# A change to a kernel

A Trainium2 kernel in Tile. Each change is traced through the code before it is run; then its result is given, and at the end why.

## The inputs

From the reference program:

~~~python
D_MODEL = 1024
BATCH = 1
SEQ = 1024
DEPTH = 2
HEAD_DIM = 64
N_A_LAYERS = DEPTH // 2
N_B_LAYERS = DEPTH - N_A_LAYERS
MAIN_W = (3 * D_MODEL) // 4
DIFF_HEADS = MAIN_W // (2 * HEAD_DIM)
DIFF_W = DIFF_HEADS * 2 * HEAD_DIM
SB_HEADS = MAIN_W // HEAD_DIM
SB_W = SB_HEADS * HEAD_DIM
MEM_HEADS = 4
MEM_LEN = 256
MEM_W = D_MODEL - MAIN_W
MEM_HEAD_DIM = MEM_W // MEM_HEADS
MIX_W = DIFF_W + MEM_W
A_IN = 3 * DIFF_W + MEM_W + MIX_W
B_IN = SB_W + MEM_W + MIX_W
ROPE_DIM = HEAD_DIM // 4
ROPE_THETA = 500000.0
BLOCK = 128
EPS = 1e-6
kernel_name = "yoco_diffattn_stickbreak_memory_hybrid"
_drawn_inputs = setup_inputs
def setup_inputs(seed: int = 0) -> dict:
    key = jax.random.key(seed)
    ks = jax.random.split(key, 24)
    nrm = lambda k, shape: jax.random.normal(k, shape, jnp.float32)
    gain = lambda k, shape: 1.0 + 0.02 * nrm(k, shape)
    s_in = D_MODEL ** -0.5
    return {
        "x": nrm(ks[0], (BATCH, SEQ, D_MODEL)),
        "mem": nrm(ks[1], (BATCH, MEM_LEN, D_MODEL)),
        "positions": jnp.broadcast_to(jnp.arange(SEQ, dtype=jnp.int32), (BATCH, SEQ)),
        "a_norm": gain(ks[2], (N_A_LAYERS, D_MODEL)),
        "a_w_in": nrm(ks[3], (N_A_LAYERS, D_MODEL, A_IN)) * s_in,
        "a_q_norm": gain(ks[4], (N_A_LAYERS, HEAD_DIM)),
        "a_k_norm": gain(ks[5], (N_A_LAYERS, HEAD_DIM)),
        "a_lambda_q1": 0.1 * nrm(ks[6], (N_A_LAYERS, HEAD_DIM)),
        "a_lambda_k1": 0.1 * nrm(ks[7], (N_A_LAYERS, HEAD_DIM)),
        "a_lambda_q2": 0.1 * nrm(ks[8], (N_A_LAYERS, HEAD_DIM)),
        "a_lambda_k2": 0.1 * nrm(ks[9], (N_A_LAYERS, HEAD_DIM)),
        "a_subln": gain(ks[10], (N_A_LAYERS, 2 * HEAD_DIM)),
        "a_w_out": nrm(ks[11], (N_A_LAYERS, MIX_W, D_MODEL)) * (MIX_W ** -0.5),
        "kv_norm": gain(ks[12], (D_MODEL,)),
        "w_kv_shared": nrm(ks[13], (D_MODEL, 2 * SB_W)) * s_in,
        "b_norm": gain(ks[14], (N_B_LAYERS, D_MODEL)),
        "b_w_in": nrm(ks[15], (N_B_LAYERS, D_MODEL, B_IN)) * s_in,
        "b_w_out": nrm(ks[16], (N_B_LAYERS, MIX_W, D_MODEL)) * (MIX_W ** -0.5),
        "mem_norm": gain(ks[17], (DEPTH, D_MODEL)),
        "mem_w_kv": nrm(ks[18], (DEPTH, D_MODEL, 2 * MEM_W)) * s_in,
        "mem_q_norm": gain(ks[19], (DEPTH, MEM_HEAD_DIM)),
        "mem_k_norm": gain(ks[20], (DEPTH, MEM_HEAD_DIM)),
    }
def setup_inputs(seed=0):
    import zlib
    import numpy as np
    out = dict(_drawn_inputs(seed))
    spreads = {}
    factors = {'a_norm': 3.328,
     'a_q_norm': 7.348,
     'a_k_norm': 6.316,
     'a_lambda_q1': 5.236,
     'a_lambda_k2': 8.0,
     'a_subln': 6.139,
     'kv_norm': 8.0,
     'b_norm': 8.0,
     'mem_norm': 8.0,
     'mem_q_norm': 8.0,
     'mem_k_norm': 8.0}
    for name, (base, spread) in spreads.items():
        noise = np.random.default_rng([zlib.crc32(name.encode()), seed]).standard_normal(out[name].shape)
        drawn = base * np.exp(spread * noise) if base else spread * noise
        out[name] = __import__('jax').numpy.asarray(drawn.astype(out[name].dtype))
    for name, factor in factors.items():
        out[name] = (out[name] * factor).astype(out[name].dtype)
    return out
~~~

## The kernel

This version passes the check below. Parts that the changes do not touch are left out, as marked.

~~~python
from contextlib import ExitStack
import concourse.bass as bass
import concourse.tile as tile
from concourse import mybir
from concourse._compat import with_exitstack
from concourse.masks import make_identity
F32 = mybir.dt.float32
F32R = mybir.dt.float32r
BF16 = mybir.dt.bfloat16
AF = mybir.ActivationFunctionType
ALU = mybir.AluOpType
AX = mybir.AxisListType
PSUM = bass.MemoryType.PSUM
EPS = 1e-6
# ... lines 15 to 17 left out
NH = 6
TWO_PI = 6.283185307179586476925286766559
GA, GKV, GB, GM, GS = 0, 8, 16, 24, 40
# ... lines 21 to 23 left out
    for _ in range(n):
# ... lines 25 to 32 left out
def trunk(ctx: ExitStack, tc: tile.TileContext, xT, memT, pos, gains, vecs, wA, wAm, wAg, wAo,
          wB, wBm, wBg, wBo, wM, invf, out):
    nc = tc.nc
    P = 128
    V, S, G, T = nc.vector, nc.scalar, nc.gpsimd, nc.tensor
    cst = ctx.enter_context(tc.tile_pool(name="cst", bufs=1))
    hp = ctx.enter_context(tc.tile_pool(name="hp", bufs=2))
    wp = ctx.enter_context(tc.tile_pool(name="wp", bufs=11))
    rawp = ctx.enter_context(tc.tile_pool(name="rawp", bufs=4))
    kp = ctx.enter_context(tc.tile_pool(name="kp", bufs=3))
    vp = ctx.enter_context(tc.tile_pool(name="vp", bufs=3))
    qp = ctx.enter_context(tc.tile_pool(name="qp", bufs=4))
    ep = ctx.enter_context(tc.tile_pool(name="ep", bufs=4))
    wtp = ctx.enter_context(tc.tile_pool(name="wtp", bufs=2))
    wk = ctx.enter_context(tc.tile_pool(name="wk", bufs=2))
    sm = ctx.enter_context(tc.tile_pool(name="sm", bufs=4))
    slp = ctx.enter_context(tc.tile_pool(name="slp", bufs=5))
    drp = ctx.enter_context(tc.tile_pool(name="drp", bufs=1, space=bass.MemoryType.DRAM))
    psc = ctx.enter_context(tc.tile_pool(name="psc", bufs=3, space=PSUM))
# ... lines 52 to 58 stand in the diff
    identR = cst.tile([P, P], F32R, name="identR")
    V.tensor_copy(identR, ident0)
# ... lines 61 to 63 left out
    G.affine_select(out=maskA[:, 384:], in_=maskA[:, 384:], pattern=[[-1, P]], compare_op=ALU.is_ge, fill=NEG,
                    base=0, channel_multiplier=1)
# ... lines 66 to 73 left out
    gn = cst.tile([P, 41], F32, name="gn")
# ... lines 75 to 77 left out
    def tt(eng, out_, a, b, op):
        eng.tensor_tensor(out_, a, b, op)
    def urgent(off=HP):
        return tc.high_priority(offset=off)
    def rsqrt_pool(t, n):
        with urgent():
            G.tensor_tensor(t, t, mhalf[:, :n], ALU.pow)
# ... lines 85 to 91 stand in the diff
                S.activation(w[:, 0, a:b], raw[:, a:b], AF.Copy, scale=g)
                V.scalar_tensor_tensor(w[:, 1, a:b], raw[:, a:b], g, w[:, 0, a:b].bitcast(F32),
                                       ALU.mult, ALU.subtract)
# ... lines 95 to 103 left out
    def load_packed(src, gbase=None, way="pool"):
        ws = []
        flat = src.rearrange("p k m -> p (k m)")
        for i, k0 in enumerate((0, 3, 6)):
            n = min(3, 8 - k0)
            gc = ()
            if gbase is not None:
# ... lines 111 to 116 stand in the diff
    def squares(a, x, k, eng=None):
        t = a[:, 1 if k else 0, :]
# ... lines 119 to 121 left out
    def load_x(src, c, gbase, l, hs, parts, st=None):
        st = {} if st is None else st
# ... lines 124 to 129 left out
            xs = pool.tile([P, m, 512], F32, name="xs", tag="wT" if pool is wtp else "e")
# ... lines 131 to 151 left out
        def rows():
            t = ptr.tile([P, 512], F32, name="rows", tag="tr")
            for b in range(4):
                T.matmul(t[:, b * P:(b + 1) * P], r[:, b:b + 1].broadcast_to([P, P]), identF,
                         start=True, stop=True)
            S.copy(rb[:, c * 512:(c + 1) * 512], t)
# ... lines 158 to 163 stand in the diff
    def stick_mask():
        m = keep["m"] = cst.tile([P, 1024], BF16, name="stick", tag="tab")
        G.memset(m, 0.0)
        G.affine_select(out=m[:, 896:], in_=m[:, 896:], pattern=[[-1, P]], compare_op=ALU.is_gt, fill=1.0,
                        base=0, channel_multiplier=1)
# ... lines 169 to 195 left out
        S.activation(cs, ra, AF.Sin, scale=-1.0, bias=hpi)
# ... lines 197 to 211 left out
        lv = ep.tile([P, 6, 64], F32, name="lv", tag="e")
# ... lines 213 to 222 left out
        return wk.tile([P, 4, 4, 64], F32R, name="nat", tag="nat", bufs=3)
# ... lines 224 to 226 left out
        sq = wk.tile([P, 256], F32, name="sq", tag="sq")
        S.activation(sq, ps[:, :256], AF.Square, scale=0.125)
        ss = sm.tile([P, 4], F32, name="ss", tag="ss")
        V.tensor_reduce(ss, sq.rearrange("p (g d) -> p g d", d=64), AX.X, ALU.add)
        return ss
    def head_rs(ps, er, ss=None):
        ss = head_sums(ps) if ss is None else ss
        V.tensor_scalar(ss, ss, er, None, ALU.add)
        rsqrt_pool(ss, 4)
        return ss
    def split4(A3, scale=None, eng=None):
        nat = new_nat()
        hi, lo = nat[:, :, 0:2, :], nat[:, :, 2, :]
        twice = A3.unsqueeze(2).broadcast_to([P, 4, 2, 64])
        one = nat[:, :, 1, :].bitcast(F32)
        if scale is None:
            S.copy(hi, twice)
            tt(eng or G, lo, A3, one, ALU.subtract)
        else:
            S.activation(hi, twice, AF.Copy, scale=scale)
            V.scalar_tensor_tensor(lo, A3, scale, one, ALU.mult, ALU.subtract)
        return nat
# ... lines 249 to 262 left out
    C512, C384, C256 = 648, 489, 327
# ... lines 264 to 276 left out
    def merge(main, fill):
        for _, f in mixed(main, fill):
            f()
    def mm3(o, a, b, first, last):
        T.matmul(o, a[0], b[0], start=first, stop=False)
        T.matmul(o, a[0], b[1], start=False, stop=False)
        T.matmul(o, a[1], b[0], start=False, stop=last)
    def P_chunks(u, b, hs):
        st = {}
        def go(kt):
# ... lines 287 to 294 stand in the diff
        return [(c, lambda kt=kt: go(kt)) for kt in range(8)]
    def first_P(u, hs):
        st = []
        def go(kt):
            if kt == 0:
                st.extend(psc.tile([P, 512], F32, name="pq0", tag="sc") for _ in range(3))
                st.append(ptr.tile([P, 512], F32, name="pq0", tag="tr"))
            for b in range(4):
                h, tok, w = hs[0], slice(b * P, (b + 1) * P), u.ws[kt]
                mm3(st[b][:, :u.n], (h[:, 0, kt, tok], h[:, 1, kt, tok]), (w[:, 0, :u.n], w[:, 1, :u.n]),
                    kt == 0, kt == 7)
        def ev(b):
            u.evac(b, st[b], ss[b])
        ss = {}
        def sums(b):
            ss[b] = head_sums(st[b])
        return ([(4 * C384, lambda kt=kt: go(kt)) for kt in range(8)],
                *([(0, lambda b=b, f=f: f(b)) for b in range(4)] for f in (sums, ev)))
    silu = {}
    def gate_chunks(l, t, wf, hs, c, split=False):
        st = {}
        def go(kt):
            if kt == 0:
                st["ps"] = ppj.tile([P, 512], F32, name="pg", tag="pj")
            f, h, ps = wf[t], hs[c], st["ps"]
            mm3(ps, (f(0, kt), f(1, kt)), (h[:, 0, kt, :], h[:, 1, kt, :]), kt == 0, kt == 7)
            if kt == 7 and not split:
                evac()
        def evac():
# ... lines 324 to 345 stand in the diff
    def T_chunks(u, b):
        def keys():
            t = turn_k(u.nat[b], 2)
            o = (b % 4) * P
            with urgent():
                S.copy(u.k[b // 4][:, :, o:o + P], t)
        def queries():
            u.q[b] = turn_q(u.nat.pop(b), 0)
        return [(150, keys), (280, queries)]
    def pieces_of(b):
        L = (b + 1) * P
# ... lines 357 to 367 stand in the diff
    def to_wT(w, nk, wT, qo, k0=0):
        t = ptr.tile([P, 512], F32, name="tw", tag="tr")
# ... lines 370 to 372 left out
        hi = wT[:, 0, k0:k0 + nk, qo:qo + P]
# ... lines 374 to 379 left out
        cc = b // 2
        ng = (2 * cc + 2 + 3) // 4
        def go(g):
            if b % 2 == 0 and g == 0:
                u.wT = new_wT(ng)
                k = 2 * cc + 1
                G.memset(u.wT[k // 4][:, :, k % 4, 0:P].bitcast(F32), 0.0)
            n = min(4, b + 1 - 4 * g)
            to_wT(u.w[key][:, g * 512:g * 512 + n * P], n, u.wT[g], (b % 2) * P)
            if g == (b + 4) // 4 - 1:
                u.w.pop(key)
        return [(109 * min(4, b + 1 - 4 * g), lambda g=g: go(g)) for g in range((b + 4) // 4)]
    def store_y(l, t, c, y):
        nc.sync.dma_start(y_dr[l][c // 2, t, :, (c % 2) * 256:(c % 2) * 256 + 256], y)
# ... lines 394 to 396 left out
            splits[(l, c)] = hp.tile([P, 2, 8, 512], F32R, name="yh", tag="h")
        return splits[(l, c)]
    def halves(l, t, c, P0, P1):
        tmp = wk.tile([P, 256], F32, name="tmp", tag="tmp")
        y = wk.tile([P, 256], F32, name="y", tag="y")
        S.copy(tmp[0:64, :], P0[64:128, :])
        S.copy(tmp[64:128, :], P1[0:64, :])
# ... lines 404 to 409 stand in the diff
        tt(G, yh[:, 1, t, o], y, yh[:, 0, t, o].bitcast(F32), ALU.subtract)
    rmem = cst.tile([P, 2], F32, name="rmem")
    ermem = cst.tile([P, 2], F32, name="ermem")
    class MemUnit:
# ... lines 414 to 417 left out
        def kv_products(self, banks):
# ... lines 419 to 423 left out
                    st["ps"] = [pool.tile([P, 512], F32, name="pm", tag=tag) for _ in range(2)]
                    if l == 0:
                        st["acc"] = wk.tile([P, 256], F32, name="accm", tag="y")
                x = rawp.tile([P, 384], F32, name="raw", tag="raw")[:, :256]
# ... lines 428 to 447 left out
            def take():
                if l == 0:
                    ms = ptr.tile([P, 512], F32, name="ms", tag="tr")
                    for b in range(2):
                        T.matmul(ms[:, b:b + 1], st["acc"][:, b * P:(b + 1) * P], onesD, start=True, stop=True)
                    V.tensor_scalar(rmem, ms[:, :2], EPS, None, ALU.add)
                    V.tensor_scalar(ermem, rmem, EPS, None, ALU.mult)
                    rsqrt_pool(rmem, 2)
                self.kv = []
                for mb in range(2):
# ... lines 458 to 465 stand in the diff
            st = {}
            def stats():
                self.km = kp.tile([P, 4, 256], F32R, name="km", tag="k")
                self.vm = vp.tile([P, 2, 4, 2, 64], F32R, name="vm", tag="v")
# ... lines 470 to 478 stand in the diff
                    tt(V, A3, A3, vb[:, 3 + 2 * l, :].unsqueeze(1).broadcast_to([P, 4, 64]), ALU.mult)
                    tt(V, A3, A3, rs[:, :4].unsqueeze(2).broadcast_to([P, 4, 64]), ALU.mult)
# ... lines 481 to 487 left out
            def turn(mb, i):
                ta = turn_k(st["t", mb], 2 * i)
                S.copy(self.km[:, 2 * i:2 * i + 2, mb * P:mb * P + P], ta)
            return ([(0, stats)],
                    [[(0, lambda mb=mb: prep(mb)) for mb in range(2)],
# ... lines 493 to 499 stand in the diff
               vb[:, 2 + 2 * l, :].unsqueeze(1).broadcast_to([P, 4, 64]), ALU.mult)
            tt(V, A3, A3, rs[:, :4].unsqueeze(2).broadcast_to([P, 4, 64]), ALU.mult)
            self.nat[b] = split4(A3)
        def T(self, b):
            def go(i):
                if i == 0:
                    self.q[b] = []
                self.q[b].append(turn_q(self.nat[b], 2 * i))
                if i == 1:
                    self.nat.pop(b)
            return [(280, lambda i=i: go(i)) for i in range(2)]
# ... lines 511 to 516 left out
                sc = psc.tile([P, 512], F32, name="sc", tag="sc")
# ... lines 518 to 538 left out
            def go(i):
                if b % 2 == 0 and i == 0:
                    self.wT = new_wT(2)
                to_wT(self.w[b][:, i * 512:(i + 1) * 512], 4, self.wT[i], (b % 2) * P)
                if i == 1:
                    self.w.pop(b)
# ... lines 545 to 556 left out
    class DiffUnit:
        n = 384
# ... lines 559 to 564 stand in the diff
                self.v.append(vp.tile([P, 4, 2, P], F32R, name="v", tag="v"))
            r = r_t[0][:, b:b + 1]
            rs = head_rs(ps, er_t[0][:, b:b + 1], ss)
            A = wk.tile([P, 256], F32, name="A", tag="A")
            B = wk.tile([P, 64], F32, name="B", tag="B", bufs=1)
# ... lines 570 to 588 left out
        def T(self, b):
            return T_chunks(self, b)
# ... lines 591 to 631 left out
        def W(self, b):
# ... lines 633 to 655 left out
                sp = ptr.tile([P, 512], F32, name="st", tag="tr")
# ... lines 657 to 662 left out
            def fin2():
                bc = ptr.tile([P, 512], F32, name="bc", tag="tr")
                for j in range(2):
                    T.matmul(bc[:, j * P:(j + 1) * P], st["rr"][:, j:j + 1].broadcast_to([P, P]), identF,
                             start=True, stop=True)
                y = st["og"]
# ... lines 669 to 691 stand in the diff
            ps = pieces_of(b)
            st = {}
            def go(i):
# ... lines 695 to 705 left out
                with urgent():
                    G.affine_select(out=be[:, L - P:L], in_=be[:, L - P:L], pattern=[[-1, P]],
                                    compare_op=ALU.is_gt, fill=0.0, base=0, channel_multiplier=1)
                V.tensor_tensor_scan(u[:, 0:L][:, ::-1], u[:, 0:L][:, ::-1],
# ... lines 710 to 717 stand in the diff
            cc = b // 2
            r = causal_wT(self, b, bc)
            if b % 2 == 0:
                return r, [], []
            def av(k0, k1):
# ... lines 723 to 736 left out
                tmp = self.avt
                lo, hi = (slice(0, 64), slice(64, 128))
                d, s_ = (lo, hi) if c == 0 else (hi, lo)
                S.copy(tmp[d, :], o[s_, :])
# ... lines 741 to 773 stand in the diff
                        st["a"] = kp.tile([P, 2, 512], F32, name="accs", tag="k")
                    squares(st["a"], res, m)
                    if m % 2:
# ... lines 777 to 805 stand in the diff
            t = 6 if u is mem else u.h
# ... lines 807 to 858 stand in the diff
        pieces1, stats1 = load_x(xT[1], 1, GA, 0, hs0, ((4, wtp), (2, ep), (2, ep)))
        u.ws = []
# ... lines 861 to 870 left out
        for kt in range(8):
            if kt == 2:
                r.append((0, rope_tables))
            if kt in (0, 1, 2, 4):
                r.append(pieces[(0, 1, 2, 4).index(kt)])
# ... lines 876 to 887 stand in the diff
            for u, a in ss.get(n - lag, []):
                r, av, fin = u.W(a)
                ws.append(r)
                avs.append(av)
                nf += fin
            sc = [u.S(a) for u, a in ss.get(n, [])]
            T_ = ts.get(n, [])
            flat = lambda x: [z for y in x for z in y]
            if l == 0:
                sc = flat(sc)
                ws, avs = flat(ws), flat(avs)
                if n >= 48:
                    main += fins[:1] + ws + sc[:2] + avs + fins[1:] + sc[2:] + T_
# ... lines 901 to 907 stand in the diff
                main += flat(order)
            fins = nf
            merge(main, fills.get(n, []) + tail.get(n, []))
        for _, f in fins:
            f()
    x1_st = {}
    hs0, hs1 = [None, None], [None, None]
    mems = [MemUnit(0), MemUnit(1)]
    NS = 8 * (NH + 1)
    def ends(l, wo):
        load0, go0 = out_proj(l, 0, wo)
        load1, go1 = out_proj(l, 1, wo)
        tail = {NS - 5: load0, NS - 3: go0[0:6] + go0[8:14], NS - 2: go0[6:8] + go0[14:24],
# ... lines 921 to 939 stand in the diff
    c = np.ascontiguousarray
# ... lines 941 to 947 stand in the diff
    a["memT"] = c(kt(f["mem"][0].T))
    a["pos"] = c(f["positions"][0].reshape(8, 128).T)
# ... lines 950 to 955 left out
    heads = []
    for h in range(6):
        s = [w[:, o + k * 384 + h * 64:o + k * 384 + h * 64 + 64] for o in (0, 768) for k in (0, 1)]
        heads.append(kt(np.concatenate(s + [w[:, 1536 + h * 128:1536 + h * 128 + 128]], axis=1)))
    a["wA"] = c(np.stack(heads))
    a["wAm"] = c(kt(w[:, 2304:2560]))
# ... lines 962 to 972 stand in the diff
    a["wM"] = c(np.stack([kt(f["mem_w_kv"][l]) for l in range(2)]))
    a["invf"] = (np.float32(500000.0) ** (-np.arange(0, 16, 2, dtype=np.float32) / np.float32(16))).astype(np.float32)
    return a
_INS = ["xT", "memT", "pos", "gains", "vecs", "wA", "wAm", "wAg", "wAo", "wB", "wBm", "wBg", "wBo", "wM", "invf"]
def kernel(**inputs):
# ... lines 978 to 985 left out
    for name in _INS:
        a = lay[name]
        arrays[f"in_{name}_dram"] = a
        args.append(nc.dram_tensor(f"in_{name}_dram", a.shape, _mybir.dt.from_np(a.dtype), kind="ExternalInput").ap())
    args.append(nc.dram_tensor("out_0_dram", (2, 8, 128, 512), _mybir.dt.from_np(_np.dtype("float32")), kind="ExternalOutput").ap())
# ... lines 991 to 996 left out
~~~

## The check

Each version is built for the chip and then run in the instruction-level simulator with its race detector on. The run must end, and the outputs must be finite and agree with the reference within bounds. A version can fail by a data race, a semaphore race, a deadlock, NaN or inf, wrong values, a read of memory that it has not written, or a refusal by the build. The simulator fills memory that was never written with NaN and refuses most reads of bytes that still belong to an earlier tile. Tile gives a tile its slot at its first write; tiles of one tag take their slots in the order in which the code first writes them, while other ready work may be reordered; a deadlock over slots is found when the kernel is built.

## Change 1, to the kernel above

~~~diff
--- before.py
+++ after.py
@@ -52,7 +52,7 @@
     ppj = ctx.enter_context(tc.tile_pool(name="ppj", bufs=2, space=PSUM))
     ptr = ctx.enter_context(tc.tile_pool(name="ptr", bufs=3, space=PSUM))
     y_dr = [drp.tile([2, 8, P, 512], F32, name=f"y_dr{l}") for l in range(2)]
-    kv_dr = drp.tile([P, 2, 512], F32, name="kv_dr")
+    v_dr = [[drp.tile([P, 4, 256], F32, name=f"v_dr{h}{c}") for c in range(2)] for h in range(NH)]
     x1_dr = drp.tile([2, P, 8, 512], F32, name="x1_dr")
     ident0 = ep.tile([P, P], F32, name="ident0", tag="e")
     make_identity(nc, ident0)
@@ -85,7 +85,10 @@
     def load_w(src, n, gcols=(), way="pool", raw=None):
         if raw is None:
             raw = rawp.tile([P, 384], F32, name="raw", tag="raw")
-            nc.sync.dma_start(raw[:, :n], src)
+            if len(src.shape) == 3:
+                nc.sync.dma_start(raw[:, :n].rearrange("p (k m) -> p k m", m=P), src)
+            else:
+                nc.sync.dma_start(raw[:, :n], src)
         w = wp.tile([P, 2, 384], F32R, name="w", tag="w")
         if way == "vector" and gcols:
             for a, b, g in gcols:
@@ -111,6 +114,50 @@
                 gc = [(j * P, (j + 1) * P, gn[:, gbase + k0 + j:gbase + k0 + j + 1]) for j in range(n)]
             ws.append(load_w(flat[:, k0 * P:(k0 + n) * P], n * P, gc, way))
         return lambda part, kt: ws[kt // 3][:, part, (kt % 3) * P:(kt % 3 + 1) * P]
+    def load_turned(ws, i, src, gbase, way="act"):
+        k0, n = 3 * i, min(3, 8 - 3 * i)
+        if way == "vector":
+            gc = [(j * P, (j + 1) * P, gn[:, gbase + k0 + j:gbase + k0 + j + 1]) for j in range(n)]
+            ws[i] = load_w(src[:, k0:k0 + n, :], n * P, gc, way)
+            return
+        raw = rawp.tile([P, 384], F32, name="raw", tag="raw")[:, :n * P]
+        r3 = raw.rearrange("p (k m) -> p k m", k=n)
+        nc.sync.dma_start(r3, src[:, k0:k0 + n, :])
+        tt(G, r3, r3, gn[:, gbase + k0:gbase + k0 + n].unsqueeze(2).broadcast_to([P, n, P]), ALU.mult)
+        w = ws[i] = wp.tile([P, 2, 384], F32R, name="w", tag="w")
+        S.copy(w[:, 0, :n * P], raw)
+        tt(G, w[:, 1, :n * P], raw, w[:, 0, :n * P].bitcast(F32), ALU.subtract)
+    def of_turned(ws):
+        return lambda part, kt: ws[kt // 3][:, part, (kt % 3) * P:(kt % 3 + 1) * P]
+    def load_flat(ws, kt, src, gbase, st, way="act", last=None):
+        raw = rawp.tile([P, 384], F32, name="raw", tag="raw")[:, :256]
+        if len(src.shape) == 3:
+            nc.sync.dma_start(raw.rearrange("p (j m) -> p j m", j=2), src.rearrange("j p m -> p j m"))
+        else:
+            nc.sync.dma_start(raw, src)
+        def new():
+            return wp.tile([P, 768], F32R, name="wf", tag="w")
+        j = kt % 3
+        if kt < 6:
+            if j < 2:
+                st[j] = new()
+            hi, lo = (st[j][:, 0:256], st[j][:, 256:512]) if j < 2 else (st[0][:, 512:768], st[1][:, 512:768])
+        elif last is None:
+            f = new()
+            hi, lo = f[:, 0:256], f[:, 256:512]
+        else:
+            if kt == 6:
+                st["x"] = last.tile([P, 2, 2, 256], F32R, name="wx", tag="v")
+            hi, lo = st["x"][:, kt - 6, 0, :], st["x"][:, kt - 6, 1, :]
+        g = gn[:, gbase + kt:gbase + kt + 1]
+        if way == "vector":
+            S.activation(hi, raw, AF.Copy, scale=g)
+            V.scalar_tensor_tensor(lo, raw, g, hi.bitcast(F32), ALU.mult, ALU.subtract)
+        else:
+            G.tensor_scalar(raw, raw, g, 0.0, ALU.mult, ALU.add)
+            S.copy(hi, raw)
+            tt(G, lo, raw, hi.bitcast(F32), ALU.subtract)
+        ws[kt] = (hi, lo)
     r_t = [cst.tile([P, 8], F32, name=f"r_t{l}") for l in range(2)]
     er_t = [cst.tile([P, 8], F32, name=f"er_t{l}") for l in range(2)]
     rb = cst.tile([P, 1024], F32, name="rb")
@@ -158,6 +205,21 @@
         k0s = [sum(m for m, _ in parts[:i]) for i in range(len(parts))]
         return ([(0, lambda a=(k0, m, pool): piece(*a)) for k0, (m, pool) in zip(k0s, parts)],
                 [(40, norms), (880, rows)])
+    def load_h(src, c, hs, st):
+        _, ((_, norms), (_, rows)) = load_x(src, c, None, 1, hs, ((2, ep),) * 4, st)
+        xs = [None] * 4
+        def load(i):
+            xs[i] = ep.tile([P, 2, 512], F32, name="xs", tag="e")
+            nc.sync.dma_start(xs[i], src[:, 2 * i:2 * i + 2, :])
+        def piece(kt):
+            if kt == 0:
+                hs[c] = hp.tile([P, 2, 8, 512], F32R, name="h", tag="h")
+            x, h = xs[kt // 2][:, kt % 2, :], hs[c]
+            tt(G if kt % 2 else V, x, x, rb[:, c * 512:(c + 1) * 512], ALU.mult)
+            S.copy(h[:, 0, kt, :], x)
+            tt(V, h[:, 1, kt, :], x, h[:, 0, kt, :].bitcast(F32), ALU.subtract)
+        return ([(0, lambda i=i: load(i)) for i in range(4)], [(40, norms)], [(880, rows)],
+                [(0, lambda kt=kt: piece(kt)) for kt in range(8)])
     rope = cst.tile([P, 2, 8, 2, 16], F32, name="rope", tag="tab")
     cg, sg = rope[:, 0], rope[:, 1]
     keep = {}
@@ -287,8 +349,8 @@
             if kt == 0:
                 st["ps"] = ppj.tile([P, 512], F32, name="pq", tag="pj")
             h, tok, w = hs[b // 4], slice((b % 4) * P, (b % 4 + 1) * P), u.ws[kt]
-            mm3(st["ps"][:, :u.n], (h[:, 0, kt, tok], h[:, 1, kt, tok]), (w[:, 0, :u.n], w[:, 1, :u.n]),
-                kt == 0, kt == 7)
+            w = w if isinstance(w, tuple) else (w[:, 0, :u.n], w[:, 1, :u.n])
+            mm3(st["ps"][:, :u.n], (h[:, 0, kt, tok], h[:, 1, kt, tok]), w, kt == 0, kt == 7)
             if kt == 7:
                 u.evac(b, st["ps"])
         c = C384 if u.n == 384 else C256
@@ -324,22 +386,24 @@
             ps = st["ps"]
             tok = slice(c * 512, c * 512 + 512)
             sl = silu[(l, t, c)] = slp.tile([P, 512], F32, name="sl", tag="sl")
+            if l == 1 and t < NH:
+                S.activation(sl, ps, AF.Sigmoid)
+                tt(V, sl, sl, ps, ALU.mult)
+                return
             if l == 0:
                 tt(V, sl, ps, rb[:, tok], ALU.mult)
-                for o in (0, 256):
-                    g = sl[:, o:o + 256]
-                    a = wk.tile([P, 256], F32, name="ga", tag="tmp")
-                    e = wk.tile([P, 256], F32, name="ge", tag="tmp")
-                    S.activation(a, g, AF.Abs)
-                    G.tensor_scalar(e, g, 0.0, None, ALU.min)
-                    S.activation(a, a, AF.Tanh, scale=0.5)
-                    S.activation(e, e, AF.Exp)
-                    V.scalar_tensor_tensor(e, a, 1.0, e, ALU.add, ALU.mult)
-                    V.scalar_tensor_tensor(g, e, 0.5, g, ALU.mult, ALU.mult)
             else:
-                tt(V, sl, ps, rb[:, tok], ALU.mult)
-                S.activation(ps, sl, AF.Sigmoid)
-                tt(V, sl, sl, ps, ALU.mult)
+                S.copy(sl, ps)
+            for o in (0, 256):
+                g = sl[:, o:o + 256]
+                a = wk.tile([P, 256], F32, name="ga", tag="tmp")
+                e = wk.tile([P, 256], F32, name="ge", tag="tmp")
+                S.activation(a, g, AF.Abs)
+                G.tensor_scalar(e, g, 0.0, None, ALU.min)
+                S.activation(a, a, AF.Tanh, scale=0.5)
+                S.activation(e, e, AF.Exp)
+                V.scalar_tensor_tensor(e, a, 1.0, e, ALU.add, ALU.mult)
+                V.scalar_tensor_tensor(g, e, 0.5, g, ALU.mult, ALU.mult)
         return [(C512, lambda kt=kt: go(kt)) for kt in range(8)] + ([(0, evac)] if split else [])
     def silu_cols(l, t, c):
         return silu[(l, t, c // 2)][:, c % 2 * 256:c % 2 * 256 + 256]
@@ -357,11 +421,11 @@
         return [(o, min(512, L - o)) for o in range(0, L, 512)]
     def scores(u, c, b, i):
         o, n = pieces_of(b)[i]
-        q, k = u.q[b], u.k[i]
+        (qh, ql), k = u.stacks(b, c), u.k[i]
         sc = psc.tile([P, 512], F32, name="sc", tag="sc")
         m = max(n, 256)
-        T.matmul(sc[:, :m], q[:, 2 * c, :], k[:, c, :m], start=True, stop=False)
-        T.matmul(sc[:, :m], q[:, 2 * c + 1, :], k[:, c, :m], start=False, stop=True)
+        T.matmul(sc[:, :m], qh, k[:, c, :m], start=True, stop=False)
+        T.matmul(sc[:, :m], ql, k[:, c, :m], start=False, stop=True)
         return sc[:, :n]
     def scores_cost(n):
         return 2 * 0.4245 * max(n, 256) + 30
@@ -404,6 +468,11 @@
         tt(V, y[0:64, :], P0[0:64, :], tmp[0:64, :], ALU.add)
         tt(V, y[64:128, :], P1[64:128, :], tmp[64:128, :], ALU.add)
         tt(G, y, y, silu_cols(l, t, c), ALU.mult)
+        if l == 0:
+            split_y(l, t, c, y)
+        else:
+            store_y(l, t, c, y)
+    def split_y(l, t, c, y):
         yh = y_split(l, c // 2)
         o = slice(c % 2 * 256, c % 2 * 256 + 256)
         S.copy(yh[:, 0, t, o], y)
@@ -458,8 +527,6 @@
                     raw = slp.tile([P, 512], F32, name="kvp", tag="sl")
                     S.copy(raw, st["ps"][mb])
                     self.kv.append(raw)
-                    if l == 1:
-                        nc.sync.dma_start(kv_dr[:, mb], raw)
             return [(4 * C256, lambda kt=kt: go(kt)) for kt in range(8)] + [(20, take)]
         def kv_chunks(self):
             l = self.l
@@ -470,9 +537,6 @@
                 st["nat"] = []
                 for mb in range(2):
                     ps = self.kv[mb]
-                    if l == 1:
-                        ps = slp.tile([P, 512], F32, name="kvm", tag="sl")
-                        nc.sync.dma_start(ps, kv_dr[:, mb])
                     r = rmem[:, mb:mb + 1]
                     rs = head_rs(ps, ermem[:, mb:mb + 1])
                     A3 = ps[:, :256].rearrange("p (g d) -> p g d", d=64)
@@ -493,7 +557,7 @@
                      [(140, lambda mb=mb, i=i: turn(mb, i)) for mb in range(2) for i in range(2)]])
         def evac(self, b, ps):
             l = self.l
-            rs = head_rs(ps, er_t[l][:, b:b + 1])
+            rs = head_rs(ps, er_t[0][:, b:b + 1] if l == 0 else EPS)
             A = wk.tile([P, 256], F32, name="A", tag="A")
             A3 = A.rearrange("p (g d) -> p g d", d=64)
             tt(V, A3, ps[:, :256].rearrange("p (g d) -> p g d", d=64),
@@ -559,6 +623,8 @@
         def __init__(self, h):
             self.h = h
             self.k, self.v, self.nat, self.q, self.w, self.l2 = [], [], {}, {}, {}, {}
+        def stacks(self, b, c):
+            return self.q[b][:, 2 * c, :], self.q[b][:, 2 * c + 1, :]
         def evac(self, b, ps, ss=None):
             if b % 4 == 0:
                 self.k.append(kp.tile([P, 2, 512], F32R, name="k", tag="k"))
@@ -669,23 +735,46 @@
                 V.scalar_tensor_tensor(y, y, 1.0 - LAMBDA_INIT, bc[:, :256], ALU.mult, ALU.mult)
                 store_y(0, self.h, c, y)
             return (r, [(654, lambda k=k: av(k, k + 2)) for k in range(0, b + 1, 2)], [(20, fin1), (440, fin2)])
+    def turned_chunks(name, ws, c, take):
+        st = {}
+        def go(kt):
+            if kt == 0:
+                st["ps"] = ppj.tile([P, 512], F32, name=name, tag="pj")
+            f, h = of_turned(ws), hs1[c]
+            mm3(st["ps"], (f(0, kt), f(1, kt)), (h[:, 0, kt, :], h[:, 1, kt, :]), kt == 0, kt == 7)
+            if kt == 7:
+                take(st["ps"])
+        return [(C512, lambda kt=kt: go(kt)) for kt in range(8)]
+    zeroed = []
+    LOW, HIGH = slice(0, 64), slice(64, 128)
     class StickUnit:
-        n = 384
         def __init__(self, h):
             self.h = h
-            self.k, self.v, self.nat, self.q, self.w = [], [], {}, {}, {}
-        def evac(self, b, ps):
-            if b % 4 == 0:
-                self.k.append(kp.tile([P, 2, 512], F32R, name="k", tag="k"))
-                self.v.append(vp.tile([P, 4, 4, 64], F32R, name="v", tag="v"))
-            r = r_t[1][:, b:b + 1]
-            self.nat[b] = split4(ps[:, :256].rearrange("p (g d) -> p g d", d=64), r)
-            v = self.v[b // 4][:, b % 4, :, :]
-            pv = ps[:, 256:384].rearrange("p (c d) -> p c d", c=2)
-            S.activation(v[:, 0:4:3, :], pv, AF.Copy, scale=r)
-            V.scalar_tensor_tensor(v[:, 1:3, :], pv, r, v[:, 0:4:3, :].bitcast(F32), ALU.mult, ALU.subtract)
-        def T(self, b):
-            return T_chunks(self, b)
+            self.k, self.v, self.q, self.w = [None, None], [None, None], {}, {}
+        def stacks(self, b, c):
+            hi, lo = self.q[b // 4]
+            tok = slice((b % 4) * P, (b % 4 + 1) * P)
+            return hi[c][:, tok], lo[:, c, tok]
+        def take_q(self, c, ps):
+            hi = [qp.tile([P, 512], F32R, name="qh", tag="q") for _ in range(2)]
+            lo = wk.tile([P, 2, 512], F32R, name="ql", tag="nat", bufs=3)
+            if len(zeroed) < 3:
+                zeroed.append(lo)
+                G.memset(lo[HIGH, 0, :].bitcast(F32), 0.0)
+                G.memset(lo[LOW, 1, :].bitcast(F32), 0.0)
+            for i, d in enumerate((LOW, HIGH)):
+                S.copy(hi[i][d, :], ps[d, :])
+                tt(V, lo[d, i, :], ps[d, :], hi[i][d, :].bitcast(F32), ALU.subtract)
+                S.copy(hi[i][(HIGH, LOW)[i], :], ps[d, :])
+            self.q[c] = hi, lo
+        def take_k(self, c, ps):
+            k = self.k[c] = kp.tile([P, 2, 512], F32R, name="k", tag="k")
+            for i, d in enumerate((LOW, HIGH)):
+                S.copy(k[d, i, :], ps[d, :])
+                tt(V, k[(HIGH, LOW)[i], i, :], ps[d, :], k[d, i, :].bitcast(F32), ALU.subtract)
+        def load_v(self, c):
+            self.v[c] = vp.tile([P, 4, 4, 64], F32R, name="v", tag="v")
+            nc.sync.dma_start(self.v[c].rearrange("p b g d -> p b (g d)").bitcast(F32), v_dr[self.h][c])
         def S(self, bc):
             b, c = bc
             L = (b + 1) * P
@@ -710,8 +799,6 @@
                                      keep["m"][:, 1024 - L:1024][:, ::-1], 1.0, ALU.mult, ALU.max)
                 tt(V, be[:, :L], be[:, :L], u[:, 1:L + 1], ALU.mult)
                 self.w[bc] = be
-                if c == 1:
-                    self.q.pop(b)
             return [(scores_cost(n), lambda i=i: go(i)) for i, (o, n) in enumerate(ps)]
         def W(self, bc):
             b, c = bc
@@ -741,33 +828,57 @@
                 tt(V, self.y[d, :], o[d, :], tmp[d, :], ALU.add)
                 if c == 1:
                     tt(G, self.y, self.y, silu_cols(1, self.h, cc), ALU.mult)
-                    store_y(1, self.h, cc, self.y)
+                    (split_y if self.h == NH - 1 else store_y)(1, self.h, cc, self.y)
             return r, [(436, lambda k=k: av(k, k + 2)) for k in range(0, b + 1, 2)], []
+    def value_chunks(p, ws, b):
+        st = {}
+        def go(kt):
+            if kt == 0:
+                st["ps"] = ppj.tile([P, 512], F32, name="pv", tag="pj")
+            h, tok = hs1[b // 4], slice((b % 4) * P, (b % 4 + 1) * P)
+            ps = st["ps"]
+            mm3(ps[:, :256], (h[:, 0, kt, tok], h[:, 1, kt, tok]), ws[kt], kt == 0, kt == 7)
+            if kt < 7:
+                return
+            for i, tag in enumerate(("sq", "A")):
+                v = wk.tile([P, 4, 64], F32R, name="vs", tag=tag)
+                pv = ps[:, 128 * i:128 * i + 128].rearrange("p (c d) -> p c d", c=2)
+                S.copy(v[:, 0:4:3, :], pv)
+                tt(V, v[:, 1:3, :], pv, v[:, 0:4:3, :].bitcast(F32), ALU.subtract)
+                nc.sync.dma_start(v_dr[2 * p + i][b // 4][:, b % 4, :], v.rearrange("p g d -> p (g d)").bitcast(F32))
+        return [(C256, lambda kt=kt: go(kt)) for kt in range(8)]
     def out_proj(l, c, wo):
         st = {}
         x1_st[c] = st
         def load(t):
             yh = y_split(l, c)
+            if l == 1:
+                ys = wp.tile([P, 512], F32, name="ys", tag="w")
+                nc.sync.dma_start(ys, y_dr[l][c, t])
+                S.copy(yh[:, 0, t, :], ys)
+                tt(G, yh[:, 1, t, :], ys, yh[:, 0, t, :].bitcast(F32), ALU.subtract)
+                return
             ys = vp.tile([P, 2, 512], F32, name="ys", tag="v")
             nc.sync.dma_start(ys, y_dr[l][c, t:t + 2].rearrange("t p n -> p t n"))
-            if l == 0:
-                for j in range(2):
-                    G.tensor_scalar(yh[:, 0, t + j, :], ys[:, j, :], 1.0, 0.0, ALU.mult, ALU.add)
-                    tt(G, yh[:, 1, t + j, :], ys[:, j, :], yh[:, 0, t + j, :].bitcast(F32), ALU.subtract)
-            else:
-                S.copy(yh[:, 0, t:t + 2, :], ys)
-                tt(V, yh[:, 1, t:t + 2, :], ys, yh[:, 0, t:t + 2, :].bitcast(F32), ALU.subtract)
+            for j in range(2):
+                G.tensor_scalar(yh[:, 0, t + j, :], ys[:, j, :], 1.0, 0.0, ALU.mult, ALU.add)
+                tt(G, yh[:, 1, t + j, :], ys[:, j, :], yh[:, 0, t + j, :].bitcast(F32), ALU.subtract)
+        order = tuple(range(8)) if l == 0 else (0, 1, 2, 3, 4, 6, 7, 5)
         def go(m, i):
             if i == 0:
                 st["f", m] = load_packed(wo[m], way="act" if m < 2 else "vector")
                 st["ps", m] = ppj.tile([P, 512], F32, name="po", tag="pj")
-                if m % 2 == 0:
+                if l == 1:
+                    st["res", m] = wp.tile([P, 512], F32, name="res", tag="w")
+                    nc.sync.dma_start(st["res", m], x1_dr[c][:, m, :])
+                elif m % 2 == 0:
                     st["res"] = vp.tile([P, 2, 512], F32, name="res", tag="v")
-                    nc.sync.dma_start(st["res"], (xT[c] if l == 0 else x1_dr[c])[:, m:m + 2, :])
+                    nc.sync.dma_start(st["res"], xT[c][:, m:m + 2, :])
             f, yh, ps = st["f", m], y_split(l, c), st["ps", m]
-            mm3(ps, (f(0, i), f(1, i)), (yh[:, 0, i, :], yh[:, 1, i, :]), i == 0, i == 7)
+            t = order[i]
+            mm3(ps, (f(0, t), f(1, t)), (yh[:, 0, t, :], yh[:, 1, t, :]), i == 0, i == 7)
             if i == 7:
-                res = st["res"][:, m % 2, :]
+                res = st["res"][:, m % 2, :] if l == 0 else st["res", m]
                 tt(V, res, ps, res, ALU.add)
                 if l == 0:
                     if m == 0:
@@ -777,29 +888,25 @@
                         nc.sync.dma_start(x1_dr[c, :, m - 1:m + 1, :], st["res"])
                 else:
                     nc.sync.dma_start(out[c, m], res)
-        return ([(0, lambda t=t: load(t)) for t in (0, 2, 4)],
-                [(C512, lambda m=m, i=i: go(m, i)) for m in range(8) for i in range(8)])
+        items = [[(C512, lambda m=m, i=i: go(m, i)) for i in range(8)] for m in range(8)]
+        if l == 1 and c == 0:
+            items[0:2] = [items[0][:7], items[1][:7], items[0][7:], items[1][7:]]
+        return ([(0, lambda t=t: load(t)) for t in ((0, 2, 4) if l == 0 else order[:7])],
+                [x for m in items for x in m])
     def spread(a, b):
         return [x for i in range(len(a)) for x in [a[i]] + b[i * len(b) // len(a):(i + 1) * len(b) // len(a)]]
-    def plan(l, mem, hs):
-        wq, wg, wm = (wA, wAg, wAm) if l == 0 else (wB, wBg, wBm)
-        gl = None if l == 0 else GB
-        gm = () if l == 0 else [(0, 256, GB)]
-        gh = () if l == 0 else [(0, 128, GB), (128, 384, GKV)]
-        U = DiffUnit if l == 0 else StickUnit
-        groups = [U(h) for h in range(NH)] + [mem]
+    def plan(mem, hs):
+        l, wq, wg, wm = 0, wA, wAg, wAm
+        groups = [DiffUnit(h) for h in range(NH)] + [mem]
         wf, fills, ts, ss = {}, {}, {}, {}
         def add(d, n, items):
             d.setdefault(n, []).extend(items)
         def load_gate(t):
-            return [(0, lambda: wf.__setitem__(t, load_packed(wg[t], gl)))]
-        def load_u(u, ways=("pool",) * 8):
+            return [(0, lambda: wf.__setitem__(t, load_packed(wg[t])))]
+        def load_u(u):
             u.ws = [None] * 8
-            src, n, gb = (wm, 256, gm) if u is mem else (wq[u.h], 384, gh)
-            def go(kt):
-                gc = [(a, b, gn[:, g + kt:g + kt + 1]) for a, b, g in gb]
-                u.ws[kt] = load_w(src[:, kt, :], n, gc, ways[kt])
-            return [(0, lambda kt=kt: go(kt)) for kt in range(8)]
+            src, n = (wm, 256) if u is mem else (wq[u.h], 384)
+            return [(0, lambda kt=kt: u.ws.__setitem__(kt, load_w(src[:, kt, :], n))) for kt in range(8)]
         def gates(t):
             return gate_chunks(l, t, wf, hs, 0) + gate_chunks(l, t, wf, hs, 1)
         for g, u in enumerate(groups):
@@ -807,52 +914,37 @@
             for b in range(8):
                 n = 8 * g + b
                 s = n - 3
-                early = l == 0 and n < 4
+                early = n < 4
                 if g == 0:
                     if b == 0:
-                        if l == 0:
-                            a, hsum, e = first_P(u, hs)
-                            r, more, pieces1, st0, lam, s1 = start0(u, wq[0], a, load_gate(0))
-                            g0, g1 = (gate_chunks(l, t, wf, hs, c, True) for c in range(2))
-                            add(fills, 0, r + more + hsum + g0[:5] + st0[:1] + g0[5:8] + pieces1 + g1[:3] + st0[1:] + g0[8:] + e + lam)
-                            add(fills, 1, g1[3:8])
-                            norms1 = s1[:1], s1[1:] + g1[8:]
-                        else:
-                            first[l] = load_u(u, ("vector", "vector", "vector", "pool") * 2)
-                            add(fills, s, load_gate(0))
-                    if l == 1 and b == 3:
-                        add(fills, s, gates(0))
+                        a, hsum, e = first_P(u, hs)
+                        r, more, pieces1, st0, lam, s1 = start0(u, wq[0], a, load_gate(0))
+                        g0, g1 = (gate_chunks(l, t, wf, hs, c, True) for c in range(2))
+                        add(fills, 0, r + more + hsum + g0[:5] + st0[:1] + g0[5:8] + pieces1 + g1[:3] + st0[1:] + g0[8:] + e + lam)
+                        add(fills, 1, g1[3:8])
+                        norms1 = s1[:1], s1[1:] + g1[8:]
                 elif b == 0:
                     gs = gates(t)
                     if u is mem:
                         a, (p, e) = mem.kv_chunks()
                         turned = p[:1] + e[:1] + p[1:] + e[1:]
-                        if l == 0:
-                            kv = mem.kv_products((ppj, "pj"))
-                            add(fills, s, kv[:2] + spread(kv[2:], load_u(u)))
-                            add(fills, s + 1, a + load_gate(6) + gs[:8] + spread(gs[8:], turned))
-                        else:
-                            add(fills, s - 1, a)
-                            add(fills, s, spread(spread(gs, turned), load_u(u)))
+                        kv = mem.kv_products((ppj, "pj"))
+                        add(fills, s, kv[:2] + spread(kv[2:], load_u(u)))
+                        add(fills, s + 1, a + load_gate(6) + gs[:8] + spread(gs[8:], turned))
                     else:
                         add(fills, s, spread(gs[:8], load_u(u)))
-                        add(fills, s + 2 + l, gs[8:])
+                        add(fills, s + 2, gs[8:])
                 elif b == 4 and u is mem:
                     add(fills, s, load_gate(7) + gates(7))
                 if not early:
                     p = P_chunks(u, b, hs)
-                    if l == 0 and n == 4:
+                    if n == 4:
                         p = norms1[0] + p[:6] + norms1[1] + p[6:]
                     add(fills, s, p)
-                if b == 5 and g + 1 < len(groups) - (l == 0):
-                    add(fills, s, load_gate(6 if groups[g + 1] is mem else groups[g + 1].h))
+                if b == 5 and g + 2 < len(groups):
+                    add(fills, s, load_gate(groups[g + 1].h))
                 add(ts, 1 + n // 2 if early else n - 1, u.T(b))
-                if isinstance(u, StickUnit):
-                    if b % 2:
-                        add(ss, n, [(u, (b - 1, 0)), (u, (b, 0))])
-                        add(ss, n + 1, [(u, (b - 1, 1)), (u, (b, 1))])
-                else:
-                    add(ss, 2 + n // 2 if early else n, [(u, b)])
+                add(ss, 2 + n // 2 if early else n, [(u, b)])
         return fills, ts, ss
     def start0(u, wq, products, more):
         pieces, stats = load_x(xT[0], 0, GA, 0, hs0, ((1, ep), (1, ep), (2, ep), (4, wtp)))
@@ -876,12 +968,94 @@
             r.append((0, lambda kt=kt: w(kt)))
             r.append(products[kt])
         return r, more, pieces1, stats, [(0, lambdas)], stats1
-    first = {}
+    def plan1(mem, hs, after):
+        U = [StickUnit(h) for h in range(NH)]
+        fills, ts, ss, wf = {}, {}, {}, {}
+        def add(n, *items):
+            for x in items:
+                fills.setdefault(n, []).extend(x)
+        def loads(key, src, gbase, way="act"):
+            wf[key] = [None] * 3
+            return [(0, lambda i=i: load_turned(wf[key], i, src, gbase, way)) for i in range(3)]
+        def flat_loads(key, src, gbase, way="act", last=None):
+            ws, st = wf.setdefault(key, [None] * 8), {}
+            return [(0, lambda kt=kt: load_flat(ws, kt, src(kt), gbase, st, way, last)) for kt in range(8)]
+        def gate(t, c):
+            return gate_chunks(1, t, {t: of_turned(wf["g", t])}, hs, c)
+        def q(h, c):
+            return turned_chunks("pq", wf["q", h], c, lambda ps: U[h].take_q(c, ps))
+        def k(h, c):
+            return turned_chunks("pk", wf["k", h], c, lambda ps: U[h].take_k(c, ps))
+        def load_q(h):
+            return loads(("q", h), wB[h], GB)
+        def load_k(h):
+            return loads(("k", h), wB[NH + h], GKV)
+        def load_g(t):
+            return loads(("g", t), wBg[t], GB)
+        def load_pair(p):
+            return flat_loads(("v", p), lambda kt: wB[2 * NH + 2 * p:2 * NH + 2 * p + 2, :, kt, :], GKV)
+        def pair(p):
+            return [x for b in range(8) for x in value_chunks(p, wf["v", p], b)]
+        def v(h, c):
+            return [(0, lambda: U[h].load_v(c))]
+        mem.ws = wf["m"] = [None] * 8
+        first = flat_loads("m", lambda kt: wBm[:, kt, :], GB, "vector", vp)
+        mp = [P_chunks(mem, b, hs) for b in range(8)]
+        a, (p, e) = mem.kv_chunks()
+        turned = p[:1] + e[:1] + p[1:] + e[1:]
+        norms1, rows1, p1 = after
+        add(-3, mp[0][:4], norms1, mp[0][4:])
+        add(-2, mp[1][:6], rows1, p1, mp[1][6:], load_g(6), a)
+        add(-1, spread(mp[2], turned))
+        add(0, mp[3], load_g(7), gate(6, 0))
+        add(1, gate(6, 1), mp[4])
+        add(2, gate(7, 0), mp[5])
+        add(3, mp[6], gate(7, 1))
+        lv = load_pair(0)
+        vs = pair(0)
+        add(4, spread(mp[7], lv), vs[:8])
+        add(5, vs[8:32], load_q(0))
+        add(6, vs[32:56], load_k(0))
+        add(7, vs[56:])
+        for b in range(8):
+            ts[b - 1] = mem.T(b)
+            ss[b] = [(mem, b)]
+        for h in range(NH):
+            B = 8 + 8 * h
+            for b in range(1, 8, 2):
+                ss.setdefault(B + b, []).extend([(U[h], (b - 1, 0)), (U[h], (b, 0))])
+                ss.setdefault(B + b + 1, []).extend([(U[h], (b - 1, 1)), (U[h], (b, 1))])
+            if h > 0:
+                add(B - 3, load_q(h))
+                add(B - 2, load_k(h))
+            add(B - 1, v(h, 0))
+            add(B + 3, v(h, 1))
+            if h % 2 == 0:
+                add(B - 1, load_g(h))
+                add(B + 1, load_g(h + 1))
+                work = q(h, 0) + k(h, 0) + q(h, 1) + gate(h, 0) + k(h, 1) + gate(h, 1) + gate(h + 1, 0) + gate(h + 1, 1)
+                counts = (4, 9, 8, 6, 9, 9, 8, 8, 3)
+            else:
+                work = q(h, 0) + k(h, 0) + q(h, 1) + k(h, 1)
+                counts = (4, 9, 8, 6, 5)
+                if h < NH - 1:
+                    n = (h + 1) // 2
+                    lv = load_pair(n)
+                    add(B - 1, lv[:3])
+                    add(B, lv[3:6])
+                    add(B + 1, lv[6:])
+                    work = work + pair(n)
+                    counts = (4, 9, 8, 6, 5 + 8, 16, 16, 16, 8)
+            assert sum(counts) == len(work)
+            for i, n in enumerate(counts):
+                add(B - 2 + i, work[:n])
+                work = work[n:]
+        return first, fills, ts, ss
     def run_layer(l, mem, planned, early, tail):
         fills, ts, ss = planned
         fins = []
         lag = 2 - l
-        for n in range(min(fills), max(ss) + lag + 2):
+        for n in range(min(fills), max(ss) + lag + (2 if l == 0 else 1)):
             main = list(early.get(n, []))
             ws, avs = [], []
             nf = []
@@ -901,7 +1075,7 @@
                 else:
                     main += fins[:1] + ws + T_ + sc[:2] + avs + fins[1:] + sc[2:]
             else:
-                if n < 47:
+                if n > 8:
                     order = [T_] + ws[:1] + sc[:1] + ws[1:2] + sc[1:2] + avs + sc[2:] + ws[2:]
                 else:
                     order = ws + sc + [T_] + avs
@@ -921,19 +1095,22 @@
                 NS - 1: go0[24:36], NS: load1 + go0[36:48], NS + 1: go0[48:64]}
         return tail, go0[64:], go1
     tail, go0, go1 = ends(0, wAo)
-    run_layer(0, mems[0], plan(0, mems[0], hs0), {}, tail)
-    planned = plan(1, mems[1], hs1)
+    run_layer(0, mems[0], plan(mems[0], hs0), {}, tail)
     kv = mems[1].kv_products((psc, "sc"))
-    p0, s0 = load_x(x1_dr[0], 0, None, 1, hs1, ((2, ep),) * 4, x1_st[0])
-    p1, s1 = load_x(x1_dr[1], 1, None, 1, hs1, ((2, ep),) * 4, x1_st[1])
-    rest = p0 + go1[:24] + s0[:1] + go1[24:32] + s0[1:] + go1[32:57] + first[1] + go1[57:]
-    merge(kv, go0 + rest[:-8])
-    merge([], rest[-8:])
-    merge([], p1)
+    d0, n0, r0, p0 = load_h(x1_dr[0], 0, hs1, x1_st[0])
+    d1, n1, r1, p1 = load_h(x1_dr[1], 1, hs1, x1_st[1])
+    first, fills, ts, ss = plan1(mems[1], hs1, (n1, r1, p1))
+    rest = d0 + go1[:4] + n0 + go1[4:10] + r0 + spread(go1[10:50], p0) + d1[:3] + go1[50:57] + first + go1[57:] + d1[3:]
+    merge(kv, go0 + rest[:-12])
+    merge([], rest[-12:])
     stick_mask()
-    tail, go0, go1 = ends(1, wBo)
-    run_layer(1, mems[1], planned, {-1: s1[:1], 0: s1[1:]}, tail)
-    merge([], go0 + go1)
+    load0, go0 = out_proj(1, 0, wBo)
+    load1, go1 = out_proj(1, 1, wBo)
+    B = 8 * NH
+    tail = {B + 1: load0[:4], B + 2: load0[4:], B + 3: go0[:5], B + 4: go0[5:10] + load1[:4], B + 5: go0[10:14] + load1[4:],
+            B + 6: go0[14:24], B + 7: go0[24:33], B + 8: go0[33:43], B + 9: go0[43:51]}
+    run_layer(1, mems[1], (fills, ts, ss), {}, tail)
+    merge([], go0[51:] + go1)
 def _layout(inputs):
     import numpy as np
     f = {k: np.asarray(v) for k, v in inputs.items()}
@@ -941,7 +1118,7 @@
     def kt(w):
         return w.reshape(8, 128, -1).transpose(1, 0, 2)
     def mt(w):
-        return c(w.reshape(8, 128, 8, 128).transpose(2, 1, 0, 3))
+        return c(w.reshape(8, 128, -1, 128).transpose(2, 1, 0, 3))
     a = {}
     x = f["x"][0]
     a["xT"] = c(x.reshape(2, 512, 8, 128).transpose(0, 3, 2, 1))
@@ -962,11 +1139,7 @@
     a["wAg"] = mt(w[:, 2560:3584])
     a["wAo"] = mt(f["a_w_out"][0])
     w, s = f["b_w_in"][0], f["w_kv_shared"]
-    heads = []
-    for h in range(6):
-        o = slice(h * 128, h * 128 + 128)
-        heads.append(kt(np.concatenate([w[:, :768][:, o], s[:, :768][:, o], s[:, 768:][:, o]], axis=1)))
-    a["wB"] = c(np.stack(heads))
+    a["wB"] = c(np.concatenate([mt(m) for m in (w[:, :768], s[:, :768], s[:, 768:])]))
     a["wBm"] = c(kt(w[:, 768:1024]))
     a["wBg"] = mt(w[:, 1024:2048])
     a["wBo"] = mt(f["b_w_out"][0])
~~~

### Trace

1. Hunks in order.
- `kv_dr` replaced by `v_dr[h][c]`, DRAM [P,4,256].
- `load_w`: 3-D source path.
- New `load_turned`, `load_flat` (tags "raw", "w", "v"), `load_h` (tags "e", "h", `rb`).
- `P_chunks`: tuple weights.
- Gate `evac`: Sigmoid branch for l=1, t<6.
- `scores` uses `u.stacks`.
- `halves` split into `split_y` / `store_y`.
- `kv_dr` round trip removed; `self.kv` stays in "sl".
- Mem `evac`: `EPS` immediate for l=1.
- `StickUnit` rewritten: `take_q` (tags "q", "nat"), `take_k` ("k"), `load_v` ("v").
- `value_chunks`: "pj", "sq", "A", stores to `v_dr`.
- `out_proj`: `ys`, `res` on "w" for l=1; new `order`.
- `plan` for layer 0 only; `plan1` new; loop range, ordering, tail.
- Layout: `wB` becomes [18,128,8,128].

2. `take_q`, writes to `lo`. `lo = wk.tile([P, 2, 512], ..., tag="nat", bufs=3)` is a new tile on each call. The loop writes `lo[d, i, :]`: i=0 writes `lo[LOW, 0, :]`, i=1 writes `lo[HIGH, 1, :]`. The other halves, `lo[HIGH, 0, :]` and `lo[LOW, 1, :]`, are written only by the two memsets under `if len(zeroed) < 3`.

3. `take_q`, reads. `stacks` returns `lo[:, c, tok]`, all 128 partitions, and `scores` passes it as the stationary operand in `T.matmul(sc[:, :m], ql, k[:, c, :m], ...)`. For c=0 this reads `lo[HIGH, 0, tok]`; for c=1 `lo[LOW, 1, tok]`.

4. Calls by hand. `zeroed` is shared by all units, and `q(h, c)` runs for h in 0..5, c in 0..1: 12 calls.
- Call 1, q(0,0): zeroed. Call 2, q(0,1): zeroed. Call 3, q(1,0): zeroed, `len(zeroed)` becomes 3.
- Call 4, q(1,1): no memset. With h=1, B=16, `work` items 16..23 are q(1,1); counts 4, 9, 8, 6 put items 13..20 at step 16 and 21..26 at step 17, so `take_q` runs at step 17.
- First read of `self.q[1]`: `ss[B+5]` = step 21 holds (4,0),(5,0). `stacks(4, 0)` gives `lo[:, 0, 0:128]`.
Does anything write `lo[64:128, 0, 0:128]` under this tile's name? No printed line does. The code relies on zeros left in the slot by an earlier `lo` tile. Those bytes belong to the earlier tile, and the simulator refuses such a read. This happens on every schedule, whichever slot is granted. Calls 5 to 12 repeat it. It is a read of another tile's data, provided the build succeeds.

5. Would the zeros survive at all? Tag "nat" is also used by `split4` for the mem unit; its last `evac` (mp[7]) is at step 4 and `mem.T(7)` at step 6, before q(0,0) starts at step 6 and completes at 7. After that only `lo` tiles use the tag, so the values could be zero if the three zeroed tiles took three different slots. This does not change ownership of the bytes in step 4.

6. `hi` and `k`. `hi[i][d]` and `hi[i][other]` are both written by `S.copy`, so each is full. `k[d, i]` and `k[other, i]` are both written, 512 columns; the read `k[:, c, :m]` with m ≤ 512 is covered. The product is qh·khi + qh·klo + ql·khi, as intended. The subtracts take one PSUM input and one SBUF input, both starting at `d`; only the output shifts to partition 0 or 64. The passing `halves` shows shifted ScalarE copies; for a shifted VectorE output with one PSUM input the Trainium skill ("VectorE: DVE Perf Modes") states a refusal only for differing start partitions of SBUF inputs, and there is a single SBUF input here. The shifted output stays a small open risk.

7. Slots of "q" (4) and "nat" (3). h=0, B=8: q(0,0) taken at step 7, read through step 12 (`ss[B+4]` = (2,1),(3,1)); q(0,1) at step 9, read through 16; q(1,0) at step 15. At 15 the live set is q(0,1) and q(1,0): 4 `hi` tiles. q(1,1) at 17 needs q(0,1) released; its last scores are in `main` at step 16. Closed. At step 7 the mem unit's q[7] (two tiles, read by `S(7)` in `main` of step 7) plus two `hi` is 4. "nat" never exceeds 2 live `lo`.

8. Slots of "k" (3) and "v" (3). k(h,0) at B-1, k(h,1) at B+2 or B+3, both read to B+8; k(h+1,0) at B+7 is the third; k(h+1,1) comes after B+8. v(h,0) at B-1, v(h,1) at B+3, last `av` at B+9; v(h+1,0) at B+7 is the third, v(h+1,1) at B+11. In the mem phase `wx` (read to step 4), `vm`, then v(0,0) at 7: at most 3.

9. Slots of "w" (11). `first` with `last=vp`: kt 0,1,3,4 call `new()`, 4 tiles, kt 6,7 in `wx`. Gates 6 and 7 add 3 each: 10 at step 0. Gate 6 ends at step 1, gate 7 at step 3. `load_pair(0)` takes 6 at step 4: 4+6=10. Step 5: pair 6 + q 3; step 6: + k 3 = 12. `load_k(0)`'s third tile waits for the pair to end at step 7. q(0,0) `work[:4]` at step 6 and the last pair chunks `vs[56:]` at step 7 do not need k; `load_g(0)` follows `vs[56:]` in step 7's list. The waiting `S.copy` sits on ScalarE, and `vs[56:]`'s matmuls need a "pj" slot: q(0,0) holds one across steps 6 to 7, b=6's frees after its evacuation. `merge` and `mixed` are partly left out, and Tile may reorder other ready work; no cycle follows from the printed lines. A slot deadlock remains possible, not shown.

10. Removed `kv_dr`. `self.kv` holds two "sl" slots (5) from `take` to `prep` at step -1; layer-0 silu tiles are finished by then, and new gates start at step 0. Later: gate(6,0),(6,1),(7,0),(7,1) are 4; even h adds four gates as earlier ones retire. Tight.

11. `v_dr`. pair(0) writes all 8 blocks by step 7 for h=0,1; `v(0,0)` is added to step 7 after `vs[56:]`. pair(1) in h=1's work ends at B+6=22; `v(2,0)` at 23. DRAM pool tiles are dependency-tracked. The load into F32R uses `.bitcast(F32)`, so no cast on the Sync queue; whether the builder accepts DMA-written F32R as matmul input, the Trainium skill does not say.

12. Counts: even h, 8×8=64 = 4+9+8+6+9+9+8+8+3. Odd h: 32 = 4+9+8+6+5; with a pair 96 = 4+9+8+6+13+16+16+16+8. The asserts hold.

13. `out_proj` l=1. `load0` at steps 49, 50 reads t=0..4,6,7 for c=0; head 4's cc=1 store is at step 45, cc=3 at 49, `load1` at 52, 53. t=5 comes from `split_y` at step 53 and 57; `go0[14]`, the first t=5 read, is at 54. "h" (2 slots): `yh(1,0)` at 49 needs `hs1[0]` free; k(5,0) ends at 47. `yh(1,1)` at 52 needs `hs1[1]`; k(5,1) ends at 50. Closed.

14. Gate Sigmoid branch: `tt(V, sl, sl, ps, ...)` has one PSUM input. `h` is now scaled by `rb`, so dropping `r` and using `EPS` agrees. Tile sizes on shared tags do not grow: "wf" 3072 B, `lo` 4096 B, `vs` 1024 B.

15. Ranking. A build refusal or slot deadlock (steps 9, 11) would come earlier but is only possible. The read in step 4 is certain once simulation reaches h=1, step 21: the fourth `lo` tile is read on partitions it never wrote. The forecast is a refused read of an earlier tile's bytes.

Verdict before the run: it reads memory that it has not written, or goes out of bounds (chance of passing: 4 in 100).

### Result

The version read memory that it had not written, or went out of bounds.

~~~text
RuntimeError: Attempt to read data for sbuf tensor ql_11297 (id: 1646) accessed memory that's potentially conflicting with
  - ql_10340 (line 760, id: 1537)
~~~

## Trying a fix

Step 4 found this fault: `ql_11297` is likely the fourth `lo`, and `ql_10340` (line 760) an earlier one whose zeros it reads. A repair can make the zeroed halves belong to the tile read; keeping three tiles in rotation does so and preserves the three-time zeroing.

~~~diff
--- before.py
+++ after.py
@@ -758,9 +758,10 @@
         def take_q(self, c, ps):
             hi = [qp.tile([P, 512], F32R, name="qh", tag="q") for _ in range(2)]
-            lo = wk.tile([P, 2, 512], F32R, name="ql", tag="nat", bufs=3)
             if len(zeroed) < 3:
+                lo = wk.tile([P, 2, 512], F32R, name="ql", tag="nat", bufs=3)
                 zeroed.append(lo)
                 G.memset(lo[HIGH, 0, :].bitcast(F32), 0.0)
                 G.memset(lo[LOW, 1, :].bitcast(F32), 0.0)
+            lo = zeroed[(2 * self.h + c) % 3]
             for i, d in enumerate((LOW, HIGH)):
                 S.copy(hi[i][d, :], ps[d, :])
~~~

Every `lo` read now names a tile whose four halves were written: two by its memsets, two by the current call. Call n+3 reuses the tile of call n well after that tile's last scores, for example step 17 against 12. The three tiles hold all "nat" slots, but the mem unit's last use, `T(7)`, comes at step 6, before the first `lo`. A later fault in heads 2 to 5 or the tail may still be hidden. Chance of passing: 83 in 100.

The patched version passed the check.

The run confirms the cause and that the patched version builds and passes; it was not run on a chip. The patch cures the fault: each `lo` handed to `scores` has all four halves written under its own name. It keeps the three-time zeroing. The write of call n+3 waits for the last use of call n's tile, as three slots already asked. Given up: "nat" has no free slot once the third `lo` is written.

## Why change 1 failed

The deciding rule is the check's: most reads of bytes that still belong to an earlier tile are refused, whatever value they hold, and the matmul's read of `lo` is one of these. A zero written under an earlier tile's name is not a write of the new tile, even in the same slot.

Before the change no `zeroed` guard existed, and `StickUnit.evac` called `split4` for every b, which writes groups 0 to 2 of its new `nat` on every call. Group 3 is not written there; how `turn_q` and `turn_k` treat it stands in lines left out, but that version passed the check.

Harm on a chip is not settled (not run). The stale halves would be zero only if the three zeroed tiles took three different slots. A slot missed that way would keep `split4` data, which would enter the scores.

The trace in hindsight. Step 4 decided it; its counts hold.

Step 8 is false in "k(h,0) at B-1": k(h,0) is `work` items 8..15, and items 13..20 run at B, so `take_k` is at B. Likewise "k(h+1,0) at B+7" should be B+8. Step 13's "k(5,0) ends at 47" should be 48, still before the first write at 49. The slot conclusions stand.

Step 9 rested on left-out lines (`mixed`). The runs showed no second fault. The patched version keeps the 12-against-11 demand on "w", the shifted VectorE output and the DMA-written F32R tile. The doubts of steps 6, 9, 10 and 11 are therefore settled for the build and the simulator, not for the chip.

To carry over. When a write to a tile from a rotating tag is skipped for some of its allocations, list the bytes that each such tile has written under its own name before each read of it, and compare them with the full extent of that read.
